# A change to a kernel

A Trainium2 kernel in raw Bass. Each change is traced through the code before it is run; then its result is given, and at the end why.

## The inputs

From the reference program:

~~~python
D_MODEL = 1024
BATCH = 1
SEQ = 512
DEPTH = 2
CHUNK = 64
Q_BLOCK = 128
HEAD_DIM = 64
D_MIX = D_MODEL
A_HEADS = 6
A_LEFT_CHUNKS = 8
A_REL_MAX = 128
A_NUM_REL = CHUNK + A_REL_MAX
B_HEADS = 5
IDX_HEADS = 8
IDX_DIM = 32
TOPK_MAX = 256
C_HEADS = 5
C_Q_RANK = 384
C_KV_RANK = 256
C_NOPE = 64
C_ROPE = 32
C_V = 64
D_FF = 2816
ROPE_THETA = 10000.0
EPS = 1e-6
NEG = -1e30
A_W = A_HEADS * HEAD_DIM
B_W = B_HEADS * HEAD_DIM
C_W = C_HEADS * C_V
IN_SIZES = (A_W, A_W, A_W, B_W, B_W, B_W, IDX_HEADS * IDX_DIM, IDX_DIM, IDX_HEADS,
            C_Q_RANK, C_KV_RANK, C_ROPE)
D_IN = 3 * A_W + 3 * B_W + IDX_HEADS * IDX_DIM + IDX_DIM + IDX_HEADS + C_Q_RANK + C_KV_RANK + C_ROPE
DEPTH_2 = 1
N_MEM = 256
FOX_HEADS = D_MODEL // HEAD_DIM
FOX_W = FOX_HEADS * HEAD_DIM
SB_HEADS = D_MODEL // HEAD_DIM
SB_W = SB_HEADS * HEAD_DIM
LRU_W = D_MODEL
LRU_BLOCKS = D_MODEL // HEAD_DIM
LRU_BW = LRU_W // LRU_BLOCKS
LRU_CONV = 4
LRU_C = 8.0
MEM_HEADS = 4
MEM_W = MEM_HEADS * MEM_HD
def setup_inputs(seed=0):
    out = dict(first_inputs(seed))
    for name, value in second_inputs(seed + 1).items():
        if name != "x":
            out[name + "_2"] = value
    return out
def setup_inputs(seed=0):
    import zlib
    import numpy as np
    out = dict(_drawn_inputs(seed))
    spreads = {}
    factors = {'ffn1_norm': 3.017,
     'mix_norm': 2.918,
     'a_rel_bias': 4.658,
     'c_q_norm': 8.0,
     'c_kv_norm': 8.0,
     'ffn2_norm': 3.848,
     'attn_norm_g_2': 6.161,
     'mem_norm_g_2': 8.0,
     'fox_q_norm_g_2': 8.0,
     'fox_k_norm_g_2': 8.0,
     'lru_conv_b_2': 4.781,
     'lru_b_a_2': 46.94,
     'lru_b_x_2': 40.879,
     'mem_q_norm_g_2': 8.0,
     'mem_k_norm_g_2': 8.0,
     'b_gate_2': 29.943,
     'ffn_norm_g_2': 14.202,
     'ffn_conv_b_2': 40.447}
    for name, (base, spread) in spreads.items():
        noise = np.random.default_rng([zlib.crc32(name.encode()), seed]).standard_normal(out[name].shape)
        drawn = base * np.exp(spread * noise) if base else spread * noise
        out[name] = __import__('jax').numpy.asarray(drawn.astype(out[name].dtype))
    for name, factor in factors.items():
        out[name] = (out[name] * factor).astype(out[name].dtype)
    return out
~~~

## The kernel

This version passes the check below. Parts that the changes do not touch are left out, as marked.

~~~python
from contextlib import ExitStack
import numpy as np
import concourse.bass as bass
from concourse import mybir
F32 = mybir.dt.float32
F32R = mybir.dt.float32r
ACT = mybir.ActivationFunctionType
ALU = mybir.AluOpType
P = 128
S = 512
D = 1024
KT = D // P
TT = S // P
LAYERS = 2
# ... lines 15 to 18 left out
NMEM = 256
# ... lines 20 to 29 left out
V_FFN1, V_MIX, V_CQ, V_CKV, V_FFN2, NVL = 0, 8, 16, 19, 21, 29
# ... lines 31 to 34 left out
U_GU, U_DN = 2 * FT, FT
# ... lines 36 to 40 left out
U_WO = U_UKV + 2
U_FFN2 = U_WO + KT
# ... lines 43 to 58 left out
U_UP2 = _u; _u += U_GU
# ... lines 60 to 62 left out
def build(nc, A, out, stage=99):
    ctx = ExitStack()
    def sem(name):
        return ctx.enter_context(nc.semaphore(name))
# ... lines 67 to 75 left out
    X = sb("x", [P, KT, S])
# ... lines 77 to 88 left out
    SG = sb("s_ring", [P, 2, S])
    GU = sb("gu_ring", [P, 2, S])
    T = sb("t_ring", [P, 2, 520])
    TMP = sb("tmp", [P, S])
    VL = sb("layer_vectors", [P, LAYERS, NVL])
    VC = sb("this_layers_vectors", [P, NVL])
    V2 = sb("block2_vectors", [P, NV2])
    RS = sb("root_mean_square", [P, 2, 8])
    RR = sb("its_reciprocal", [P, 2, 8])
# ... lines 98 to 104 left out
    B = [nc.alloc_psum_tensor(f"bank{i}", [P, S], F32) for i in range(8)]
    def c_block(i):
        return CON[:, i, :]
    raw_in = [sem(f"raw_in{i}") for i in range(RING)]
    w_hi = sem("w_hi")
# ... lines 110 to 116 stand in the diff
    nm_stat = sem("norm_summed")
    nm_rt = sem("norm_root")
    nm_rr = sem("norm_reciprocal")
# ... lines 120 to 126 stand in the diff
    gl_done = sem("gl_done")
    dn_done = sem("down_done")
    out_st = sem("out_stored")
    passed = sem("passed")
    def pass_wait(e):
        e.sem_inc(passed, 1)
# ... lines 133 to 136 left out
    def load(sp, q, c, dst, src):
        sp.wait_ge(w_lo, q * RING + (c + 1))
        pass_wait(sp)
        sp.dma_start(dst, src).then_inc(raw_in[slot(c)], 16)
    def load_cols(sp, q, c, w, c0, width=P):
        dst = raw_tile(c, KT, P)
        load(sp, q, c, dst if width == P else dst[:, :, 0:width],
             w[:, bass.ds(c0, width)].rearrange("(k p) c -> p k c", p=P))
    def hi(act, q, c):
# ... lines 146 to 149 left out
        act.activation(WH[:, slot(c), :], RAW[:, slot(c), :], ACT.Copy).then_inc(w_hi, 1)
    def lo(dve, q, c):
# ... lines 152 to 154 left out
        dve.tensor_tensor(WL[:, slot(c), :], RAW[:, slot(c), :], WH[:, slot(c), :].bitcast(F32),
                          ALU.subtract).then_inc(w_lo, 1)
    def products(pe, bank, c, cols, xh, xl, start=True, stop=True):
        return product3(pe, bank, WH[:, slot(c), cols], WL[:, slot(c), cols], xh, xl, start, stop)
    def product3(pe, bank, wh, wl, xh, xl, start, stop):
        pe.matmul(bank, wh, xh, start=start, stop=False)
        pe.matmul(bank, wl, xh, start=False, stop=False)
        return pe.matmul(bank, wh, xl, start=False, stop=stop)
    def split_ready(pe, q, c):
        pe.wait_ge(w_lo, q * RING + (c + 5))
    def norm_act(act, src, n, width, dim, t0, n0, ready, stat_bank, dst=None):
        act.drain()
        for k in range(n):
            ready(act, k)
            act.wait_ge(nm_stat, t0 + max(k + 1, 2))
            act.activation(SG[:, k % 2, 0:width], src(k), ACT.Square).then_inc(nm_sq, 1)
        act.wait_ge(nm_stat, t0 + (n + 2))
        act.activation(RS[:, 0, 0:width // P], stat_bank[:, 0:width // P], ACT.Sqrt,
                       bias=EPSC[:, 0:1], scale=1.0 / dim).then_inc(nm_rt, 1)
# ... lines 174 to 180 stand in the diff
            for t in range(width // P):
                last = pe.matmul(stat_bank[:, t:t + 1], SG[:, k % 2, t * P:(t + 1) * P], ONE[:, 0:1],
                                 start=(k == 0 and t == 0), stop=(k == n - 1), skip_group_check=True)
            last.then_inc(nm_stat, 1)
        pe.wait_ge(nm_rr, n0 + 1)
        for t in range(width // P):
# ... lines 187 to 208 stand in the diff
        return X[:, k, :]
    def ffn_sp(sp, q, c, wg, wu, wd):
# ... lines 211 to 215 left out
    def down_sp(sp, q, c, wd):
        def rows(qq, cc, k):
            load(sp, qq, cc, RAW[:, slot(cc), :], wd[bass.ds(k, P), :])
# ... lines 219 to 224 left out
    def down_split(split, e, q, c):
        split(e, q, c + AHEAD)
        with e.Fori(0, 4) as i:
            for t in range(4):
                split(e, q + i, c + 1 + t + AHEAD)
# ... lines 230 to 235 stand in the diff
                hi(act, q + i, c + 2 * t + AHEAD)
                act.wait_ge(w_used, (q + i) * RING + (c + 2 * t + 5))
                act.wait_ge(gu_done, j + 1)
                act.activation(SG[:, t, :], B[2 * t][:, :], ACT.Silu).then_inc(silu_done, 1)
                hi(act, q + i, c + 2 * t + 1 + AHEAD)
                act.wait_ge(gu_done, j + 3)
                act.activation(GH[:, i * 2 + t, :], GU[:, t, :], ACT.Copy).then_inc(gh_done, 1)
        down_split(hi, act, q + FT // 2, c)
    def ffn_dve(dve, q, c, f):
        with dve.Fori(0, FT // 2) as i:
            for t in range(2):
# ... lines 247 to 251 left out
                dve.wait_ge(gl_done, j + 1)
                dve.tensor_tensor(GU[:, t, :], SG[:, t, :], B[2 * t + 1][:, :], ALU.mult).then_inc(gu_done, 1)
        down_split(lo, dve, q + FT // 2, c)
    def x_update_dve(dve, f, scale, x0):
        for m in range(KT):
            dve.wait_ge(dn_done, f * KT + (m + 1))
            dve.scalar_tensor_tensor(x_tile(m), B[m][:, :], scale, x_tile(m), ALU.mult,
                                     ALU.add).then_inc(x_done, 1)
    def ffn_pool(pool, f):
        with pool.Fori(0, FT // 2) as i:
            for t in range(2):
                pool.wait_ge(gh_done, f * FT + i * 2 + (t + 1))
                pool.tensor_tensor(GL[:, i * 2 + t, :], GU[:, t, :], GH[:, i * 2 + t, :].bitcast(F32),
                                   ALU.subtract).then_inc(gl_done, 1)
    def ffn_pe(pe, q, c, f, h_ready):
        def tile(qq, cc, bank, ready=None):
            split_ready(pe, qq, cc)
            for k in range(KT):
                if ready:
                    ready(k)
# ... lines 272 to 284 stand in the diff
    def down_pe(pe, q, c, f):
        def rows(qq, cc, k, start=False, stop=False, order=range(KT)):
            split_ready(pe, qq, cc)
            for m in order:
                if start and m == 0:
                    pe.wait_ge(gu_done, f * FT + FT + 2)
                last = products(pe, B[m][:, :], cc, slice(m * P, (m + 1) * P), GH[:, k, :], GL[:, k, :],
# ... lines 292 to 294 left out
            if stop:
                pe.drain()
                pe.sem_inc(w_used, 1)
            else:
                last.then_inc(w_used, 1)
        pe.wait_ge(gl_done, f * FT + (FT - 1 + 2))
        rows(q, c, 0, start=True, order=[4, 5, 6, 7, 0, 1, 2, 3])
        pe.wait_ge(gl_done, f * FT + (FT + 2))
        pass_wait(pe)
# ... lines 304 to 319 left out
    CQH = g("c_q_hi", 42, [P, 3, S], F32R)
    CQL = g("c_q_lo", 48, [P, 3, S], F32R)
    CKH = g("c_kv_hi", 54, [P, 2, S], F32R)
    CKL = g("c_kv_lo", 58, [P, 2, S], F32R)
# ... lines 324 to 346 left out
    bm_ev = sem("bias_ready")
# ... lines 348 to 360 left out
    def item(unit, kind, dst, M=P, kt=KT, col=0, stride=P, scale=1.0, rows=None, cos=0, units=1):
# ... lines 362 to 396 left out
    def project_pe(pe, q, c, items, p0, r0, xh, xl, ready=None, width=S, hn0=0, post_ready=None):
        r = -1
        todo = {}
        for s in range(len(items) + 2):
            if s < len(items):
# ... lines 402 to 411 left out
                if unit_ends(items, s):
                    pe.drain()
                    pe.sem_inc(w_used, x["units"])
            if s - 2 >= 0 and s - 2 < len(items) and items[s - 2]["kind"] == "hnorm":
# ... lines 416 to 418 left out
                for t in range(width // P):
                    src = RR[:, rr % 2, t:t + 1].to_broadcast([P, P]) if nc_ == 1 else TMP[:, t * P:(t + 1) * P]
                    last = pe.transpose(B[4 + rr % 2][:, t * P:(t + 1) * P], src, c_block(C_ID))
                last.then_inc(post_mm, 1)
            if 1 <= s <= len(items) and items[s - 1]["kind"] not in ("copy", "skip"):
# ... lines 424 to 442 left out
                bank = B[4 + r % 2]
# ... lines 444 to 447 left out
                else:
                    src = T[0:M, r % 2, 0:S] if x["kind"] == "rope" else x["dst"][x["rows"]] \
# ... lines 450 to 453 left out
    def project_act(act, q, c, items, p0, r0, width=S, hn0=0, guard=None):
# ... lines 455 to 458 left out
        for s in range(len(items) + 1):
            if s < len(items):
# ... lines 461 to 463 left out
                M = x["M"]
                src = B[s % 4][0:M, 0:width]
                act.wait_ge(pj_mm, p0 + (s + 1))
                dst = x["dst"]
                if x["kind"] not in ("copy", "skip"):
                    r += 1
                if in_ring(x):
                    act.wait_ge(post_done, r0 + (r + 1))
                    dst = T[0:M, r % 2, 0:width]
                elif dst.shape[0] < M:
                    src = B[s % 4][x["rows"], 0:width]
# ... lines 475 to 494 left out
    def project_dve(dve, q, c, items, p0, r0, width=S, hn0=0):
        dve.drain()
        for s in range(len(items) + 2):
# ... lines 498 to 507 left out
            if 1 <= s <= len(items) and items[s - 1]["kind"] not in ("copy", "skip"):
# ... lines 509 to 522 left out
                bank = B[4 + r % 2]
                if x["kind"] == "v":
                    dve.tensor_copy(x["dst"], bank[:, 0:width // P * M].rearrange("p (t m) -> p t m", m=M)
                                    ).then_inc(post_done, 1)
# ... lines 527 to 529 left out
                src = T[0:M, r % 2, 0:S] if x["kind"] == "rope" else x["dst"][rows] \
                    if x["dst"].shape[0] == M else x["dst"]
                dst = x["dst"] if x["kind"] == "rope" else src
# ... lines 533 to 607 left out
    def step(i, width, qk, mask, v, out, group, kts=None):
# ... lines 609 to 611 left out
        for n, (h, low) in enumerate(heads):
# ... lines 613 to 642 left out
    def attend_pe(pe, steps, n0, y0, per_group=1, open_last=False, joined=False, hook=None):
# ... lines 644 to 680 left out
    def attend_act(act, steps, n0, y0, g0, y_of, per_group=1, open_last=False):
        act.drain()
        for n in range(len(steps) + 5):
            if n < len(steps):
                w = steps[n]["width"]
                act.wait_ge(smax_done, n0 + (n + 3))
# ... lines 687 to 689 left out
            if 2 <= n < len(steps) + 2:
                m = n - 2
                w = steps[m]["width"]
                act.wait_ge(tr_done, n0 + (m + 3))
                act.wait_ge(pv_done, n0 + (m + 1))
                act.activation(GU[:, m % 2, 0:w], B[2 + m % 2][:, 0:w], ACT.Copy).then_inc(pt_done, 1)
            group = take_heads(steps, n, open_last)
            if group is not None:
                act.wait_ge(o_done, g0 + (group + 1))
                for bank, dst_hi, dst_lo in y_of(group):
                    act.activation(dst_hi, B[bank][:, :], ACT.Copy).then_inc(y_hi, 1)
    def attend_dve(dve, steps, n0, y0, g0, y_of, per_group=1, open_last=False, hook=None):
        dve.drain()
        for n in range(len(steps) + 5):
            if n < len(steps):
# ... lines 705 to 708 left out
                dve.wait_ge(qk_done, n0 + (n + 1))
                dve.wait_ge(tr_done, n0 + (n + 1))
                pass_wait(dve)
# ... lines 712 to 714 left out
            if 1 <= n < len(steps) + 1:
                m = n - 1
                w = steps[m]["width"]
                dve.wait_ge(exp_done, n0 + (m + 1))
                dve.reciprocal(RSUM[:, m % 2:m % 2 + 1], SUM[:, m % 2:m % 2 + 1])
                dve.drain()
                dve.tensor_scalar(SG[:, m % 2, 0:w], SG[:, m % 2, 0:w], RSUM[:, m % 2:m % 2 + 1], None,
                                  ALU.mult).then_inc(nrm_done, 1)
            group = take_heads(steps, n, open_last)
            if group is not None:
                for a, (bank, dst_hi, dst_lo) in enumerate(y_of(group)):
                    dve.wait_ge(y_hi, y0 + (per_group * group + a + 1))
                    dve.tensor_tensor(dst_lo, B[bank][:, :], dst_hi.bitcast(F32), ALU.subtract).then_inc(y_lo, 1)
# ... lines 728 to 730 left out
    def bias_dma(pool, l, ext, r_ready):
        for h in range(6):
# ... lines 733 to 736 left out
            pass_wait(pool)
            pool.dma_start(T[:, h % 2, 0:S], bass.AP(ext.tensor, (l * 6 + h) * (5 * P), [[1, P], [1, S]])
                           ).then_inc(bm_in[h % 2], 16)
    def bias_pe(pe, l, h):
        pe.wait_ge(bm_in[h % 2], l * 48 + 16 * (h // 2 + 1))
        pe.wait_ge(bm_ev, l * 6 + (h + 1))
        pe.matmul(B[7][:, :], c_block(C_J), T[:, h % 2, 0:S], start=True, stop=True).then_inc(bm_mm, 1)
    def bias_dve(dve, l, h):
        dve.drain()
        dve.wait_ge(bm_mm, l * 6 + (h + 1))
        dve.tensor_tensor(BM[:, h % 2, :], B[7][:, :], MASK[:, :], ALU.add).then_inc(bm_ev, 1)
# ... lines 748 to 751 left out
    def out_pe(pe, q, c, x0, ready):
        for m in range(KT):
            split_ready(pe, q, c + m)
            if m >= 4:
                pe.wait_ge(x_done, x0 + (m - 3))
# ... lines 757 to 762 left out
    def out_dve(dve, q, c):
        dve.drain()
        for m in range(KT):
            lo(dve, q, c + m + AHEAD)
            dve.wait_ge(w_used, q * RING + (c + m + 5))
            dve.tensor_tensor(x_tile(m), B[m % 4][:, :], x_tile(m), ALU.add).then_inc(x_done, 1)
    QL = U_LAYER // RING
    N_T, N_N = 8 + 8 + 3 + 2 + 8, 5
# ... lines 771 to 773 left out
    def cq_tile(k):
        return CQR[:, k, :]
    def ckv_tile(k):
        return CKR0[:, :] if k == 0 else CKR1[:, :]
    cq_parts = (lambda k: CQH[:, k, :]), (lambda k: CQL[:, k, :])
    ckv_parts = (lambda k: CKH[:, k, :]), (lambda k: CKL[:, k, :])
    def wait_x(e, value):
        return lambda _, k: e.wait_ge(x_done, value + (k + 1))
# ... lines 782 to 788 left out
    def layer_act(act, l):
        q = l * QL
        norm_act(act, x_tile, KT, S, D, l * N_T, l * N_N, lambda e, k: e.wait_ge(x_done, l * XL + (k + 1)), B[0],
                 h_parts())
        ffn_act(act, q, 0, l * 2)
        norm_act(act, x_tile, KT, S, D, l * N_T + 8, l * N_N + 1,
                 lambda e, k: e.wait_ge(x_done, l * XL + (KT + k + 1)), B[0], h_parts())
        project_act(act, q, U_MIX, mix_items, l * N_ITEMS, l * N_POSTS)
        no_wait = lambda e, k: None
        norm_act(act, cq_tile, 3, S, 384, l * N_T + 16, l * N_N + 2, no_wait, B[6], cq_parts)
        norm_act(act, ckv_tile, 2, S, 256, l * N_T + 19, l * N_N + 3, no_wait, B[6], ckv_parts)
# ... lines 800 to 806 left out
        norm_act(act, x_tile, KT, S, D, l * N_T + 21, l * N_N + 4,
                 lambda e, k: e.wait_ge(x_done, l * XL + (2 * KT + k + 1)), B[4], h_parts())
        ffn_act(act, q, U_FFN2, l * 2 + 1)
# ... lines 810 to 825 stand in the diff
        def hook(e, n):
            if n % 4 == 2 and n // 4 + 1 < 6:
# ... lines 828 to 835 left out
        attend_dve(dve, c_steps, l * N_STEPS + N_A, l * 8, l * 8, layer_y, open_last=True, hook=hook_c)
        for _ in rounds:
# ... lines 838 to 882 stand in the diff
        def hook(e, n):
            if n % 4 == 1 and n // 4 + 1 < 6:
                bias_pe(e, l, n // 4 + 1)
        attend_pe(pe, a_steps, l * N_STEPS, l * 8, hook=hook)
        project_pe(pe, q, U_UQ, c_items, l * N_ITEMS + len(mix_items), l * N_POSTS + len(posts(mix_items)),
                   lambda k, s: (cq_parts if s < 5 else ckv_parts)[0](k),
                   lambda k, s: (cq_parts if s < 5 else ckv_parts)[1](k),
# ... lines 890 to 892 left out
        attend_pe(pe, c_steps, l * N_STEPS + N_A, l * 8, open_last=True)
# ... lines 894 to 900 stand in the diff
    MEMH = g("mem_hi", 16, [P, KT, NMEM], F32R)
    MEML = g("mem_lo", 32, [P, KT, NMEM], F32R)
    MEMK = g("mem_k", 48, [P, KT, NMEM])
    MEMV = g("mem_v", 56, [P, 2, D])
    MEMQT = g("mem_q", 64, [P, KT, S])
    MEMR = g("mem_raw", 80, [P, KT, NMEM])
# ... lines 907 to 928 left out
    mx_done = sem("branch_mixed")
# ... lines 930 to 954 left out
    lyl_done = sem("lru_y_lo")
# ... lines 956 to 958 left out
    cv_done = sem("ffn_conv_ready")
    C0, T0, N0 = BLOCK2, LAYERS * N_T, LAYERS * N_N
    P0, R0 = LAYERS * N_ITEMS, LAYERS * N_POSTS
    X0 = LAYERS * XL + KT
    mem_parts = (lambda k: MEMH[:, k, :]), (lambda k: MEML[:, k, :])
    def v2(col):
        return V2[:, col:col + 1]
# ... lines 966 to 996 left out
    mem_steps = [step(i, NMEM, [(MEMQT[:, 2 * h + a, i * P:(i + 1) * P], MEMK[:, 2 * h + a, :]) for a in range(2)],
                      MASK[:, 0:NMEM],
                      lambda kt, c, h=h: MEMV[:, kt, h * NMEM + c.start:h * NMEM + c.stop],
# ... lines 1000 to 1013 left out
    def branch_sp(sp, c, n):
        with sp.Fori(0, KT // 2) as i:
            for t in range(2):
# ... lines 1017 to 1022 stand in the diff
                hi(act, i, c + 2 * t + AHEAD)
                act.wait_ge(w_used, i * RING + (c + 2 * t + 5))
                act.wait_ge(mx_done, m + 1)
                act.activation(SG[:, t, :], B[2 * t][:, :], ACT.Sigmoid, bias=v2_at(i * 2 + (W_BG + n * KT + t))
                               ).then_inc(sg_done, 1)
                hi(act, i, c + 2 * t + 1 + AHEAD)
    def branch_dve(dve, c, b, n):
        dve.drain()
        with dve.Fori(0, KT // 2) as i:
            for t in range(2):
# ... lines 1033 to 1038 left out
                if b == 0:
                    dve.tensor_tensor(mixed, SG[:, t, :], B[2 * t + 1][:, :], ALU.mult).then_inc(mx_done, 1)
                else:
                    dve.tensor_tensor(GU[:, t, :], SG[:, t, :], B[2 * t + 1][:, :], ALU.mult).then_inc(mx_done, 1)
# ... lines 1043 to 1045 left out
    def branch_pe(pe, c, b, ready):
        hh, hl = h_parts()
        def tile(i, cc, bank, xh, xl):
            split_ready(pe, i, cc)
            for k in range(KT):
                last = products(pe, bank, cc, slice(k * P, (k + 1) * P), xh(k), xl(k), k == 0, k == KT - 1)
            last.then_inc(w_used, 1)
        ready(pe)
        pass_wait(pe)
        with pe.Fori(0, KT // 2) as i:
            for t in range(2):
# ... lines 1057 to 1059 left out
                pe.wait_ge(mx_done, m + 1)
# ... lines 1061 to 1068 left out
    def sb_pe(pe, s0, v0, y0):
        for n in range(len(sb_seq) + 6):
# ... lines 1071 to 1086 left out
            if n >= 3 and (n - 3) % 4 == 3 and (n - 3) < len(sb_seq):
# ... lines 1088 to 1096 left out
                if h % 2:
                    pe.drain()
                    pe.sem_inc(o_done, 1)
# ... lines 1100 to 1102 left out
    def sb_act(act, s0, v0, g0, y_of):
        act.drain()
        for n in range(len(sb_seq) + 9):
# ... lines 1106 to 1125 left out
            if group is not None:
                act.wait_ge(o_done, g0 + (group + 1))
                for bank, dst_hi, dst_lo in y_of(group):
                    act.activation(dst_hi, B[bank][:, :], ACT.Copy).then_inc(y_hi, 1)
    def sb_dve(dve, s0, y0, y_of):
        dve.drain()
        for n in range(len(sb_seq) + 9):
            if n < len(sb_seq):
# ... lines 1134 to 1138 left out
                dve.scalar_tensor_tensor(sb_span(SPL[:, h % 2, :], kt), B[n % 4][:, sb_cols(kt)], 0.0,
                                         SG[:, n % 2, 0:w], ALU.max, ALU.add).then_inc(sp_done, 1)
            group = sb_take(n)
            if group is not None:
                for bank, dst_hi, dst_lo in y_of(group):
                    dve.wait_ge(y_hi, y0 + (group + 1))
                    dve.tensor_tensor(dst_lo, B[bank][:, :], dst_hi.bitcast(F32), ALU.subtract).then_inc(y_lo, 1)
# ... lines 1146 to 1148 left out
    def sb_pool(pool, s0):
        for n, (h, kt) in enumerate(sb_seq):
            pool.wait_ge(sp_done, s0 + (n + 1))
            pass_wait(pool)
# ... lines 1153 to 1159 left out
    def lru_act(act, c):
        act.drain()
        with act.Fori(0, 4) as i:
            for t in range(2):
                hi(act, i, c + t + AHEAD)
                act.wait_ge(w_used, i * RING + (c + t + 5))
                act.activation(XP[:, t, 3:3 + S], B[t][:, :], ACT.Copy).then_inc(lx_done, 1)
# ... lines 1167 to 1183 left out
            for t in range(2):
                act.wait_ge(ly_done, i * 2 + (t + 1))
                act.activation(YH[:, i * 2 + t, :], GU[:, t, :], ACT.Copy).then_inc(lyh_done, 1)
    def lru_dve(dve, c):
# ... lines 1188 to 1213 left out
        dve.sem_inc(lam_d, 1)
        with dve.Fori(0, 4) as i:
# ... lines 1216 to 1237 left out
            for t in range(2):
# ... lines 1239 to 1243 left out
                dve.wait_ge(lyl_done, i * 2 + (t + 1))
                dve.tensor_tensor(GU[:, t, :], LR[:, t, :], LG[:, t, :], ALU.mult).then_inc(ly_done, 1)
    def lru_pool(pool):
        pool.wait_ge(cum_done, 2 * len(sb_seq))
        for name, dst in (("lru_w_a_2", BDA), ("lru_w_x_2", BDX)):
            pool.memset(dst[:, :, :], 0.0)
        pool.drain()
        with pool.Fori(0, 4) as i:
            pool.wait_ge(lr_done, i * 2 + 1)
            pass_wait(pool)
            for name, dst in (("lru_w_a_2", BDA), ("lru_w_x_2", BDX)):
                for b in range(2):
                    src = A[name].rearrange("(t two) d e -> two d t e", two=2)[b][:, bass.ds(i * 2, 2), :]
                    pool.dma_start(dst[64 * b:64 * b + 64, :, 64 * b:64 * b + 64], src).then_inc(bd_in, 16)
            for t in range(2):
                pool.wait_ge(lyh_done, i * 2 + (t + 1))
                pool.tensor_tensor(YL[:, i * 2 + t, :], GU[:, t, :], YH[:, i * 2 + t, :].bitcast(F32),
                                   ALU.subtract).then_inc(lyl_done, 1)
    def lru_pe(pe, c):
        hh, hl = h_parts()
        with pe.Fori(0, 4) as i:
# ... lines 1265 to 1272 left out
            for t in range(2):
# ... lines 1274 to 1277 left out
                pe.sem_inc(lr_done, 1)
    def up2_sp(sp, c):
        with sp.Fori(0, FT // 2) as i:
            for t in range(2):
# ... lines 1282 to 1287 stand in the diff
                hi(act, i, c + 2 * t + AHEAD)
                act.wait_ge(w_used, i * RING + (c + 2 * t + 5))
                act.wait_ge(cv_done, j + 1)
                act.activation(T[:, t, 2:2 + S], B[2 * t][:, :], ACT.Copy).then_inc(cg_done, 1)
                hi(act, i, c + 2 * t + 1 + AHEAD)
                act.wait_ge(cv_done, j + 3)
                act.activation(SG[:, t, :], SG[:, t, :], ACT.Silu).then_inc(silu_done, 1)
                act.wait_ge(gu_done, j + (f * FT + 3))
                act.activation(GH[:, i * 2 + t, :], GU[:, t, :], ACT.Copy).then_inc(gh_done, 1)
        down_split(hi, act, FT // 2, c)
    def up2_dve(dve, c, f):
        dve.memset(T[:, :, 0:2], 0.0)
        dve.drain()
        with dve.Fori(0, FT // 2) as i:
            for t in range(2):
# ... lines 1303 to 1305 left out
                dve.tensor_scalar(SG[:, t, :], T[:, t, 2:2 + S], v2_at(j + (W_FW + 2 * FT)), v2_at(j + W_FB),
                                  ALU.mult, ALU.add)
                for k in (1, 0):
                    dve.drain()
                    last = dve.scalar_tensor_tensor(SG[:, t, :], T[:, t, k:k + S], v2_at(j + (W_FW + k * FT)),
                                                    SG[:, t, :], ALU.mult, ALU.add)
                last.then_inc(cv_done, 1)
# ... lines 1313 to 1315 left out
                dve.wait_ge(gl_done, j + (f * FT + 1))
                dve.tensor_tensor(GU[:, t, :], SG[:, t, :], B[2 * t + 1][:, :], ALU.mult).then_inc(gu_done, 1)
# ... lines 1318 to 1335 stand in the diff
    FOX_C, SB_C = C0 + U_FOX, C0 + U_SB
    dram_f = nc.dram_tensor("forget_sums", (2, 16, S), F32, kind="Internal").ap()
    def block2_sp(sp):
        for m in range(16):
            load_cols(sp, 0, C0 + U_MEMKV + m, A["w_mem_kv_2"], m * P)
        for m in range(8):
            load_cols(sp, 0, C0 + U_MEMQ + m, A["w_in_2"], MEMQ + m * P)
        branch_sp(sp, C0 + U_BR["mem"], BRANCH["mem"])
        load_cols(sp, 0, C0 + U_FOXF, A["w_in_2"], FOXF, 16)
        for c, cols in ((FOX_C, (FOXQ, FOXK, FOXV)), (SB_C, (SBQ, SBK, SBV))):
            with sp.Fori(0, 2) as hb:
                for a, c0 in enumerate(cols):
                    for t in range(4):
                        load_cols(sp, hb * 3, c + 4 * a + t, A["w_in_2"], hb * (4 * P) + (c0 + t * P))
# ... lines 1350 to 1353 left out
        out_sp(sp, 0, C0 + U_OUT2, A["w_out_2"])
        up2_sp(sp, C0 + U_UP2)
        down_sp(sp, FT // 2, C0 + U_UP2, A["w_down_2"])
    def out_sp_last(sp):
        for m in range(KT):
            sp.wait_ge(x_done, X0 + KT + m + 1)
            sp.dma_start(out[m * P:(m + 1) * P, :], X[:, m, :]).then_inc(out_st, 16)
        sp.wait_ge(out_st, 16 * KT)
    def block2_act(act):
        norm_act(act, x_tile, KT, S, D, T0, N0, lambda e, k: e.wait_ge(x_done, X0 - KT + k + 1), B[0])
# ... lines 1364 to 1369 stand in the diff
        project_act(act, 0, C0 + U_MEMQ, memq_items, PQ, RQ, hn0=HQ)
        attend_act(act, mem_steps, SM, YM, GM, mem_y, per_group=2)
# ... lines 1372 to 1374 left out
        f = SG[0:16, 0, :]
        act.drain()
        act.activation(f, GU[0:16, 0, :], ACT.Abs)
# ... lines 1378 to 1382 left out
        pass_wait(act)
        with act.Fori(0, 2) as hb:
            project_act(act, hb * 3, FOX_C, fox_items, hb * 12 + PF, hb * 12 + RF, hn0=hb * 8 + HF_)
            attend_act(act, fox_steps, hb * 32 + SF, hb * 4 + YF, hb * 4 + GF, half_y(hb))
# ... lines 1387 to 1392 stand in the diff
        act.drain()
        act.activation(LT[:, 0, :], LT[:, 1, :], ACT.Exp, scale=-1.0).then_inc(lam_e, 1)
# ... lines 1395 to 1398 left out
        for k in range(KT):
            act.activation(HH[:, k, :], MIXED[:, k, :], ACT.Copy).then_inc(mh_done, 1)
        for m in range(KT):
            hi(act, 0, C0 + U_OUT2 + m + AHEAD)
        norm_act(act, x_tile, KT, S, D, T0 + 24, N0 + 3, lambda e, k: e.wait_ge(x_done, X0 + k + 1), B[4],
# ... lines 1404 to 1415 stand in the diff
        branch_dve(dve, C0 + U_BR["mem"], 0, BRANCH["mem"])
        lo(dve, 0, C0 + U_FOXF + AHEAD)
        y, f, s = GU[0:16, 0, :], GU[0:16, 1, :], TMP[0:16, :]
        dve.memset(FQ[:, :, :], 1.0)
        dve.memset(FK[:, :, :], 1.0)
        dve.memset(SG[0:16, 1, :], 1.0)
# ... lines 1422 to 1425 left out
        dve.scalar_tensor_tensor(s, y, 0.0, SG[0:16, 0, :], ALU.min, ALU.subtract)
        dve.drain()
        dve.tensor_tensor_scan(f, SG[0:16, 1, :], s, 0.0, ALU.mult, ALU.add)
        dve.drain()
        dve.tensor_scalar(s, f, -1.0, None, ALU.mult).then_inc(ff_f, 1)
# ... lines 1431 to 1441 left out
        dve.sem_inc(ml_done, 1)
        for k in range(KT):
            dve.wait_ge(mh_done, k + 1)
# ... lines 1445 to 1460 stand in the diff
        pool.wait_ge(ff_st, 32)
        with pool.Fori(0, 2) as hb:
            pool.wait_ge(pv_done, hb * 32 + (SF + 2))
            pass_wait(pool)
            for a, dst in enumerate((FQ, FK)):
                for c in range(2):
                    pool.dma_start(dst[a:P:32, c, :], dram_f[a, bass.ds(hb * 8 + 4 * c, 4), :]).then_inc(fq_in, 16)
# ... lines 1468 to 1474 stand in the diff
        h_of = (lambda k, s: hh(k)), (lambda k, s: hl(k))
        norm_pe(pe, KT, S, T0, N0, B[0], B[1])
# ... lines 1477 to 1483 stand in the diff
        attend_pe(pe, mem_steps, SM, YM, per_group=2)
# ... lines 1485 to 1492 left out
        pe.sem_inc(w_used, 1)
        pe.wait_ge(ff_y, 1)
        pass_wait(pe)
        with pe.Fori(0, 2) as hb:
# ... lines 1497 to 1499 left out
            pass_wait(pe)
            attend_pe(pe, fox_steps, hb * 32 + SF, hb * 4 + YF)
        branch_pe(pe, C0 + U_BR["fox"], 1, lambda e: e.wait_ge(y_lo, YS + 2))
        with pe.Fori(0, 2) as hb:
# ... lines 1504 to 1506 left out
            pass_wait(pe)
            sb_pe(pe, hb * 32, hb * 8, hb * 4 + YS)
        branch_pe(pe, C0 + U_BR["sb"], 2, lambda e: e.wait_ge(y_lo, YS + 8 + 2))
        lru_pe(pe, C0 + U_LRU)
# ... lines 1511 to 1522 stand in the diff
        with sp.Fori(0, LAYERS) as l:
            layer_sp(sp, l)
        block2_sp(sp)
# ... lines 1526 to 1536 stand in the diff
            layer_act(act, l)
        block2_act(act)
# ... lines 1539 to 1545 stand in the diff
        dve.memset(IND[:, :], 0.0)
        dve.memset(MASK[:, :], 0.0)
# ... lines 1548 to 1553 left out
        dve.sem_inc(setup, 1)
        for c in range(AHEAD):
            lo(dve, 0, c)
        with dve.Fori(0, LAYERS) as l:
            layer_dve(dve, l)
# ... lines 1559 to 1565 stand in the diff
        block2_pool(pool)
    @block.tensor
    def _(pe):
        for s, n in ((w_used, RING), (nm_stat, 2), (tr_done, 2), (pv_done, 2), (hn_st, 2), (sbv_done, 1), (lr_done, 1)):
            pe.sem_inc(s, n)
# ... lines 1571 to 1636 left out
~~~

## The check

Each version is built for the chip and then run in the instruction-level simulator with its race detector on. The run must end, and the outputs must be finite and agree with the reference within bounds. A version can fail by a data race, a semaphore race, a deadlock, NaN or inf, wrong values, a read of memory that it has not written, or a refusal by the build. The simulator fills memory that was never written with NaN and refuses most reads of bytes that still belong to an earlier tile. The race detector takes semaphore waits and drains, with what follows from them, as order. Queue order serves between TensorE's matmuls and transposes, except in the row-tile case below; on another engine it does not order a compute instruction's write after an earlier compute instruction's read, whatever the distance. It also counts as data races, when nothing orders them, two engines on one PSUM bank and 32-partition quadrant, reads included; two matmuls from different row tiles of one tiling mode into one bank and quadrant; and two Pool instructions in which different Q7 cores both read or both write the same 16 partitions, the cores being counted from each operand's start partition. A wait on an engine's compute instruction covers its earlier compute instructions. Most reads of SBUF or PSUM bytes last written under another tensor's name are refused, padding included.

## Change 1, to the kernel above

~~~diff
--- before.py
+++ after.py
@@ -110,7 +110,7 @@
     w_lo = sem("w_lo")
     w_used = sem("w_used")
     con_in = sem("con_in")
-    x_in = sem("x_in")
+    x_in = [sem(f"x_in{k}") for k in range(KT)]
     x_done = sem("x_done")
     setup = sem("setup")
     nm_sq = sem("norm_squared")
@@ -120,7 +120,8 @@
     nm_bc = sem("norm_broadcast")
     nm_hf = sem("norm_scaled")
     nm_hi = sem("norm_hi")
-    nm_lo = sem("norm_lo")
+    nm_lo_even = sem("norm_lo_even")
+    nm_lo_odd = sem("norm_lo_odd")
     silu_done = sem("silu_done")
     gu_done = sem("gu_done")
     gh_done = sem("gh_done")
@@ -174,7 +175,7 @@
         if dst is not None:
             for k in range(n):
                 act.wait_ge(nm_hf, t0 + (k + 1))
-                act.activation(dst[0](k), GU[:, k % 2, 0:width], ACT.Copy).then_inc(nm_hi, 1)
+                act.activation(dst[0](k), scaled_tile(k, n, width), ACT.Copy).then_inc(nm_hi, 1)
     def norm_pe(pe, n, width, t0, n0, stat_bank, bc_bank):
         for k in range(n):
             pe.wait_ge(nm_sq, t0 + (k + 1))
@@ -187,22 +188,42 @@
             last = pe.transpose(bc_bank[:, t * P:(t + 1) * P], RR[:, 0, t:t + 1].to_broadcast([P, P]),
                                 c_block(C_ID))
         last.then_inc(nm_bc, 1)
-    def norm_dve(dve, src, n, width, gain, t0, n0, bc_bank, in_place=False):
+    def scaled_tile(k, n, width):
+        return (SG if n == KT and k % 4 >= 2 else GU)[:, k % 2, 0:width]
+    def norm_dve(dve, src, n, width, gain, t0, n0, bc_bank, dst=None):
+        def low(k):
+            dve.wait_ge(nm_hi, t0 + (k + 1))
+            dve.tensor_tensor(dst[1](k), scaled_tile(k, n, width), dst[0](k).bitcast(F32),
+                              ALU.subtract).then_inc(nm_lo_even, 1)
         dve.drain()
         dve.wait_ge(nm_rt, n0 + 1)
         dve.reciprocal(RR[:, 0, 0:width // P], RS[:, 0, 0:width // P]).then_inc(nm_rr, 1)
+        if n < KT:
+            normed(dve, n0 - 1, 1)
         dve.wait_ge(nm_bc, n0 + 1)
         for k in range(n):
-            if not in_place:
-                dve.wait_ge(nm_lo, t0 + max(k + 1, 2))
-            dst = src(k) if in_place else GU[:, k % 2, 0:width]
-            dve.scalar_tensor_tensor(dst, src(k), gain(k), bc_bank[:, 0:width], ALU.mult,
+            scaled = scaled_tile(k, n, width) if dst else src(k)
+            ring = 4 if n == KT else 2
+            if dst and k >= ring:
+                normed(dve, n0, k - ring)
+            dve.scalar_tensor_tensor(scaled, src(k), gain(k), bc_bank[:, 0:width], ALU.mult,
                                      ALU.mult).then_inc(nm_hf, 1)
-    def norm_pool(pool, n, width, t0, dst):
-        for k in range(n):
+            if dst and k % 2:
+                low(k - 1)
+        if dst and n % 2:
+            low(n - 1)
+        padding(dve, nm_lo_even, (n + 1) // 2 if dst else 0)
+    def norm_pool(pool, n, t0, dst, width=S):
+        for k in range(1, n, 2):
             pool.wait_ge(nm_hi, t0 + (k + 1))
-            pool.tensor_tensor(dst[1](k), GU[:, k % 2, 0:width], dst[0](k).bitcast(F32),
-                               ALU.subtract).then_inc(nm_lo, 1)
+            pool.tensor_tensor(dst[1](k), scaled_tile(k, n, width), dst[0](k).bitcast(F32),
+                               ALU.subtract).then_inc(nm_lo_odd, 1)
+        padding(pool, nm_lo_odd, n // 2)
+    def padding(e, sem_, counted):
+        if counted < KT // 2:
+            e.sem_inc(sem_, KT // 2 - counted)
+    def normed(e, n0, k):
+        e.wait_ge(nm_lo_odd if k % 2 else nm_lo_even, n0 * (KT // 2) + (k // 2 + 1))
     def h_parts():
         return (lambda k: HH[:, k, :]), (lambda k: HL[:, k, :])
     def x_tile(k):
@@ -230,6 +251,7 @@
         for t in range(5):
             split(e, q, c + 17 + t + AHEAD)
     def ffn_act(act, q, c, f):
+        act.preload_act_table(ACT.Silu)
         with act.Fori(0, FT // 2) as i:
             for t in range(2):
                 j = f * FT + i * 2 + t
@@ -272,13 +294,11 @@
                 last = products(pe, bank, cc, slice(k * P, (k + 1) * P), HH[:, k, :], HL[:, k, :],
                                 k == 0, k == KT - 1)
             last.then_inc(w_used, 1)
-        h_ready(pe, KT - 1)
-        pass_wait(pe)
         with pe.Fori(0, FT // 2) as i:
             for t in range(2):
                 j = f * FT + i * 2 + t
                 pe.wait_ge(silu_done, j + 1)
-                tile(q + i, c + 2 * t, B[2 * t][:, :])
+                tile(q + i, c + 2 * t, B[2 * t][:, :], None if t else lambda k: h_ready(pe, k))
                 pe.wait_ge(gu_done, j + 1)
                 tile(q + i, c + 2 * t + 1, B[2 * t + 1][:, :])
         down_pe(pe, q + FT // 2, c, f)
@@ -810,16 +830,15 @@
     def layer_dve(dve, l):
         q = l * QL
         dve.tensor_copy(VC[:, :], VL[:, bass.ds(l, 1), :].rearrange("p a c -> p (a c)"))
-        norm_dve(dve, x_tile, KT, S, lambda k: VC[:, V_FFN1 + k:V_FFN1 + k + 1], l * N_T, l * N_N, B[1])
+        norm_dve(dve, x_tile, KT, S, lambda k: VC[:, V_FFN1 + k:V_FFN1 + k + 1], l * N_T, l * N_N, B[1], h_parts())
         ffn_dve(dve, q, 0, l * 2)
         x_update_dve(dve, l * 2, 0.5, 0)
-        norm_dve(dve, x_tile, KT, S, lambda k: VC[:, V_MIX + k:V_MIX + k + 1], l * N_T + 8, l * N_N + 1, B[1])
+        norm_dve(dve, x_tile, KT, S, lambda k: VC[:, V_MIX + k:V_MIX + k + 1], l * N_T + 8, l * N_N + 1, B[1], h_parts())
         dve.wait_ge(rope_in, l * 16 + 16)
         pass_wait(dve)
         project_dve(dve, q, U_MIX, mix_items, l * N_ITEMS, l * N_POSTS)
-        norm_dve(dve, cq_tile, 3, S, lambda k: VC[:, V_CQ + k:V_CQ + k + 1], l * N_T + 16, l * N_N + 2, B[7])
-        norm_dve(dve, ckv_tile, 2, S, lambda k: VC[:, V_CKV + k:V_CKV + k + 1], l * N_T + 19, l * N_N + 3, B[7])
-        dve.wait_ge(nm_lo, l * N_T + (21 + 2))
+        norm_dve(dve, cq_tile, 3, S, lambda k: VC[:, V_CQ + k:V_CQ + k + 1], l * N_T + 16, l * N_N + 2, B[7], cq_parts)
+        norm_dve(dve, ckv_tile, 2, S, lambda k: VC[:, V_CKV + k:V_CKV + k + 1], l * N_T + 19, l * N_N + 3, B[7], ckv_parts)
         score_dve(dve, l * N_SC)
         rounds = select_rounds(dve)
         bias_dve(dve, l, 0)
@@ -838,45 +857,46 @@
             pass
         attend_dve(dve, b_steps, l * N_STEPS + (N_A + N_C), l * 8, l * 8, layer_y)
         out_dve(dve, q, U_WO)
-        norm_dve(dve, x_tile, KT, S, lambda k: VC[:, V_FFN2 + k:V_FFN2 + k + 1], l * N_T + 21, l * N_N + 4, B[5])
+        norm_dve(dve, x_tile, KT, S, lambda k: VC[:, V_FFN2 + k:V_FFN2 + k + 1], l * N_T + 21, l * N_N + 4, B[5], h_parts())
         ffn_dve(dve, q, U_FFN2, l * 2 + 1)
         x_update_dve(dve, l * 2 + 1, 0.5, 0)
         dve.drain()
     def layer_pool(pool, l):
-        norm_pool(pool, KT, S, l * N_T, h_parts())
+        norm_pool(pool, KT, l * N_T, h_parts())
         ffn_pool(pool, l * 2)
         pool.wait_ge(dn_done, l * 16 + 8)
         pass_wait(pool)
         pool.dma_start(ROPE[:, :, :], A["rope"].rearrange("p (a s) -> p a s", s=S)).then_inc(rope_in, 16)
-        norm_pool(pool, KT, S, l * N_T + 8, h_parts())
+        norm_pool(pool, KT, l * N_T + 8, h_parts())
         pool.wait_ge(post_done, l * N_POSTS + (N_IK + 3))
         pass_wait(pool)
         for n in range(1, 4):
             pool.dma_start(IKT[32 * n:32 * n + 32, :], IKT[0:32, :]).then_inc(ik_in, 16)
-        norm_pool(pool, 3, S, l * N_T + 16, cq_parts)
-        norm_pool(pool, 2, S, l * N_T + 19, ckv_parts)
+        norm_pool(pool, 3, l * N_T + 16, cq_parts)
+        norm_pool(pool, 2, l * N_T + 19, ckv_parts)
         bias_dma(pool, l, A["bias_ext"],
                  lambda e: e.wait_ge(post_done, l * N_POSTS + (len(posts(mix_items)) + 2)))
         pool.wait_ge(smax_done, l * N_STEPS + (N_A + 2))
         pass_wait(pool)
         for h in range(1, 5):
             pool.tensor_copy(KC[64:96, h, :], KC[64:96, 0, :]).then_inc(kr_done, 1)
-        norm_pool(pool, KT, S, l * N_T + 21, h_parts())
+        norm_pool(pool, KT, l * N_T + 21, h_parts())
         ffn_pool(pool, l * 2 + 1)
     def layer_pe(pe, l):
         q = l * QL
         hh, hl = h_parts()
         norm_pe(pe, KT, S, l * N_T, l * N_N, B[0], B[1])
-        ffn_pe(pe, q, 0, l * 2, lambda e, k: e.wait_ge(nm_lo, l * N_T + (k + 3)))
+        ffn_pe(pe, q, 0, l * 2, lambda e, k: normed(e, l * N_N, k))
         norm_pe(pe, KT, S, l * N_T + 8, l * N_N + 1, B[0], B[1])
         project_pe(pe, q, U_MIX, mix_items, l * N_ITEMS, l * N_POSTS,
                    lambda k, s: hh(k), lambda k, s: hl(k),
-                   ready=lambda e, k: e.wait_ge(nm_lo, l * N_T + (8 + k + 3)))
+                   ready=lambda e, k: normed(e, l * N_N + 1, k))
         norm_pe(pe, 3, S, l * N_T + 16, l * N_N + 2, B[6], B[7])
         norm_pe(pe, 2, S, l * N_T + 19, l * N_N + 3, B[6], B[7])
         pe.wait_ge(post_done, l * N_POSTS + (len(posts(mix_items)) + 2))
         pe.wait_ge(ik_in, l * 48 + 48)
-        pe.wait_ge(nm_lo, l * N_T + (21 + 2))
+        for k in range(2):
+            normed(pe, l * N_N + 3, k)
         score_pe(pe, l * N_SC)
         pe.wait_ge(sc_rl, l * N_SC + (N_SC + 2))
         bias_pe(pe, l, 0)
@@ -894,7 +914,7 @@
         attend_pe(pe, b_steps, l * N_STEPS + (N_A + N_C), l * 8, joined=True)
         out_pe(pe, q, U_WO, l * XL + 2 * KT, lambda e, k: e.wait_ge(y_lo, l * 8 + (8 + 2)))
         norm_pe(pe, KT, S, l * N_T + 21, l * N_N + 4, B[4], B[5])
-        ffn_pe(pe, q, U_FFN2, l * 2 + 1, lambda e, k: e.wait_ge(nm_lo, l * N_T + (21 + k + 3)))
+        ffn_pe(pe, q, U_FFN2, l * 2 + 1, lambda e, k: normed(e, l * N_N + 4, k))
     MIXED = g("mixed", 0, [P, KT, S])
     YH = g("branch_hi", 16, [P, KT, S], F32R)
     YL = g("branch_lo", 32, [P, KT, S], F32R)
@@ -1017,6 +1037,7 @@
                 load_cols(sp, i, c + 2 * t, A["w_in_2"], i * (2 * P) + (GATE + n * D + t * P))
                 load_cols(sp, i, c + 2 * t + 1, A["w_branch_2"][n], i * (2 * P) + t * P)
     def branch_act(act, c, b, n):
+        act.preload_act_table(ACT.Sigmoid)
         with act.Fori(0, KT // 2) as i:
             for t in range(2):
                 m = i * 2 + (b * KT + t)
@@ -1282,6 +1303,7 @@
                 load_cols(sp, i, c + 2 * t, A["w_up_2"], i * (2 * P) + t * P)
                 load_cols(sp, i, c + 2 * t + 1, A["w_up_2"], i * (2 * P) + (FF + t * P))
     def up2_act(act, c, f):
+        act.preload_act_table(ACT.Silu)
         with act.Fori(0, FT // 2) as i:
             for t in range(2):
                 j = i * 2 + t
@@ -1318,18 +1340,18 @@
         down_split(lo, dve, FT // 2, c)
     def up2_pe(pe, c, f, h_ready):
         hh, hl = h_parts()
-        def tile(i, cc, bank):
+        def tile(i, cc, bank, ready=None):
             split_ready(pe, i, cc)
             for k in range(KT):
+                if ready:
+                    ready(k)
                 last = products(pe, bank, cc, slice(k * P, (k + 1) * P), hh(k), hl(k), k == 0, k == KT - 1)
             last.then_inc(w_used, 1)
-        h_ready(pe, KT - 1)
-        pass_wait(pe)
         with pe.Fori(0, FT // 2) as i:
             for t in range(2):
                 j = i * 2 + t
                 pe.wait_ge(cg_done, j + 1)
-                tile(i, c + 2 * t, B[2 * t][:, :])
+                tile(i, c + 2 * t, B[2 * t][:, :], None if t else lambda k: h_ready(pe, k))
                 pe.wait_ge(gu_done, j + (f * FT + 1))
                 tile(i, c + 2 * t + 1, B[2 * t + 1][:, :])
         down_pe(pe, FT // 2, c, f)
@@ -1364,6 +1386,8 @@
         act.wait_ge(nm_hf, T0 + KT)
         act.sem_inc(nm_hi, KT)
         norm_act(act, x_tile, KT, S, D, T0 + 8, N0 + 1, lambda e, k: None, B[0], h_parts())
+        for k in (KT - 2, KT - 1):
+            normed(act, N0 + 1, k)
         norm_act(act, lambda k: MEMR[:, k, :], KT, NMEM, D, T0 + 16, N0 + 2,
                  lambda e, k: e.wait_ge(mem_in, 16), B[0], mem_parts)
         project_act(act, 0, C0 + U_MEMKV, memkv_items, PM, RM, width=NMEM, hn0=HM)
@@ -1387,6 +1411,7 @@
         branch_act(act, C0 + U_BR["fox"], 1, BRANCH["fox"])
         with act.Fori(0, 2) as hb:
             project_act(act, hb * 3, SB_C, sb_items, hb * 12 + PS, hb * 4 + RB)
+            act.preload_act_table_set("natural_log_exp_and_others")
             sb_act(act, hb * 32, hb * 8, hb * 4 + GS, half_y(hb))
         branch_act(act, C0 + U_BR["sb"], 2, BRANCH["sb"])
         act.activation(LT[:, 1, :], V2[:, W_LAM:W_LAM + 8], ACT.Abs)
@@ -1404,12 +1429,12 @@
                  h_parts())
         up2_act(act, C0 + U_UP2, 4)
     def block2_dve(dve):
-        norm_dve(dve, x_tile, KT, S, lambda k: v2(W_FINAL + k), T0, N0, B[1], in_place=True)
-        norm_dve(dve, x_tile, KT, S, lambda k: v2(W_ATTN + k), T0 + 8, N0 + 1, B[1])
+        norm_dve(dve, x_tile, KT, S, lambda k: v2(W_FINAL + k), T0, N0, B[1])
+        norm_dve(dve, x_tile, KT, S, lambda k: v2(W_ATTN + k), T0 + 8, N0 + 1, B[1], h_parts())
         dve.tensor_scalar(V2[:, W_FQ:W_FQ + 1], V2[:, W_FQ:W_FQ + 1], 0.125, None, ALU.mult)
         dve.tensor_scalar(V2[:, W_MQ:W_MQ + 2], V2[:, W_MQ:W_MQ + 2], 0.0625, None, ALU.mult)
         dve.tensor_copy(MASK[:, S - P:S], c_block(C_CAUSAL))
-        norm_dve(dve, lambda k: MEMR[:, k, :], KT, NMEM, lambda k: v2(W_MEM + k), T0 + 16, N0 + 2, B[1])
+        norm_dve(dve, lambda k: MEMR[:, k, :], KT, NMEM, lambda k: v2(W_MEM + k), T0 + 16, N0 + 2, B[1], mem_parts)
         project_dve(dve, 0, C0 + U_MEMKV, memkv_items, PM, RM, width=NMEM, hn0=HM)
         project_dve(dve, 0, C0 + U_MEMQ, memq_items, PQ, RQ, hn0=HQ)
         attend_dve(dve, mem_steps, SM, YM, GM, mem_y, per_group=2)
@@ -1445,16 +1470,15 @@
             dve.tensor_tensor(HL[:, k, :], MIXED[:, k, :], HH[:, k, :].bitcast(F32), ALU.subtract
                               ).then_inc(ml_done, 1)
         out_dve(dve, 0, C0 + U_OUT2)
-        norm_dve(dve, x_tile, KT, S, lambda k: v2(W_FFN + k), T0 + 24, N0 + 3, B[5])
+        norm_dve(dve, x_tile, KT, S, lambda k: v2(W_FFN + k), T0 + 24, N0 + 3, B[5], h_parts())
         up2_dve(dve, C0 + U_UP2, 4)
         x_update_dve(dve, 4, 1.0, 0)
     def block2_pool(pool):
         pool.wait_ge(dn_done, 4 * KT)
         pool.dma_start(MEMR[:, :, :], A["memT"].rearrange("(k p) s -> p k s", p=P)).then_inc(mem_in, 16)
-        pool.wait_ge(nm_hi, T0 + KT)
-        pool.sem_inc(nm_lo, KT)
-        norm_pool(pool, KT, S, T0 + 8, h_parts())
-        norm_pool(pool, KT, NMEM, T0 + 16, mem_parts)
+        padding(pool, nm_lo_odd, 0)
+        norm_pool(pool, KT, T0 + 8, h_parts())
+        norm_pool(pool, KT, T0 + 16, mem_parts, NMEM)
         pool.wait_ge(ff_f, 1)
         pool.dma_start(dram_f[0], GU[0:16, 1, :]).then_inc(ff_st, 16)
         pool.dma_start(dram_f[1], TMP[0:16, :]).then_inc(ff_st, 16)
@@ -1468,7 +1492,7 @@
         with pool.Fori(0, 2) as hb:
             sb_pool(pool, hb * 32)
         lru_pool(pool)
-        norm_pool(pool, KT, S, T0 + 24, h_parts())
+        norm_pool(pool, KT, T0 + 24, h_parts())
         ffn_pool(pool, 4)
     def block2_pe(pe):
         hh, hl = h_parts()
@@ -1477,7 +1501,7 @@
         norm_pe(pe, KT, S, T0 + 8, N0 + 1, B[0], B[1])
         norm_pe(pe, KT, NMEM, T0 + 16, N0 + 2, B[0], B[1])
         project_pe(pe, 0, C0 + U_MEMKV, memkv_items, PM, RM, lambda k, s: mem_parts[0](k),
-                   lambda k, s: mem_parts[1](k), ready=lambda e, k: e.wait_ge(nm_lo, T0 + 16 + k + 3),
+                   lambda k, s: mem_parts[1](k), ready=lambda e, k: normed(e, N0 + 2, k),
                    width=NMEM, hn0=HM)
         project_pe(pe, 0, C0 + U_MEMQ, memq_items, PQ, RQ, *h_of, hn0=HQ)
         pe.wait_ge(post_done, RF + 2)
@@ -1511,12 +1535,11 @@
         branch_pe(pe, C0 + U_BR["lru"], 3, lambda e: e.wait_ge(lyl_done, KT + 2))
         out_pe(pe, 0, C0 + U_OUT2, X0, lambda e, k: e.wait_ge(ml_done, k + 2))
         norm_pe(pe, KT, S, T0 + 24, N0 + 3, B[4], B[5])
-        up2_pe(pe, C0 + U_UP2, 4, lambda e, k: e.wait_ge(nm_lo, T0 + 24 + k + 3))
+        up2_pe(pe, C0 + U_UP2, 4, lambda e, k: normed(e, N0 + 3, k))
     block = ctx.enter_context(nc.Block())
     credits = {}
     @block.sync
     def _(sp):
-        sp.dma_start(X[:, :, :], A["xT"].rearrange("(k p) s -> p k s", p=P)).then_inc(x_in, 16)
         sp.dma_start(CON[:, :, :], A["con"].rearrange("p (c f) -> p c f", f=P)).then_inc(con_in, 16)
         sp.dma_start(VL[:, :, :], A["vl"].rearrange("l p c -> p l c")).then_inc(con_in, 16)
         sp.dma_start(V2[:, :], A["v2"]).then_inc(con_in, 16)
@@ -1526,11 +1549,15 @@
         out_sp_last(sp)
     @block.scalar
     def _(act):
+        for k in range(KT):
+            act.dma_start(X[:, k, :], A["xT"][k * P:(k + 1) * P, :]).then_inc(x_in[k], 16)
         for s, n in ((silu_done, 2), (pj_ev, 4), (sc_rl, 2), (pt_done, 2), (sg_done, 2), (wt_done, 4),
                      (lx_done, 4), (cg_done, 2)):
             act.sem_inc(s, n)
-        act.wait_ge(x_in, 16)
         act.wait_ge(setup, 1)
+        for k in range(KT):
+            act.wait_ge(x_in[k], 16)
+            act.sem_inc(x_done, 1)
         for c in range(AHEAD):
             hi(act, 0, c)
         with act.Fori(0, LAYERS) as l:
@@ -1539,7 +1566,7 @@
     @block.vector
     def _(dve):
         for s, n in ((w_lo, RING), (gu_done, 2), (post_done, 2), (sc_acc, 2), (smax_done, 2), (y_lo, 2),
-                     (bm_ev, 1), (x_done, KT), (mx_done, 2), (cv_done, 2)):
+                     (bm_ev, 1), (mx_done, 2), (cv_done, 2)):
             dve.sem_inc(s, n)
         dve.memset(ONE[:, :], 1.0)
         dve.memset(EPSC[:, :], EPS)
@@ -1559,7 +1586,7 @@
         block2_dve(dve)
     @block.gpsimd
     def _(pool):
-        for s, n in ((nm_lo, 2), (gl_done, 2), (lyl_done, 2)):
+        for s, n in ((gl_done, 2), (lyl_done, 2)):
             pool.sem_inc(s, n)
         with pool.Fori(0, LAYERS) as l:
             layer_pool(pool, l)
~~~

### Trace

1. The diff, hunk by hunk.
- `x_in` becomes eight semaphores; `nm_lo` becomes `nm_lo_even` and `nm_lo_odd`.
- `norm_act` copies from `scaled_tile`: GU[0], GU[1], SG[0], SG[1] by k%4 when n == KT, GU only otherwise.
- `norm_dve` takes the even low parts; `norm_pool` keeps the odd ones; `padding` and `normed` are new.
- Table preloads in `ffn_act`, `branch_act`, `up2_act` and before `sb_act`.
- `ffn_pe` and `up2_pe` move `h_ready` into the first tile of each loop trip.
- `layer_dve` loses `wait_ge(nm_lo, l*N_T+23)`; `layer_pe` gets two `normed` waits.
- `block2_act` gains `normed(act, N0+1, 6 and 7)`; `block2_pool` loses `wait_ge(nm_hi, T0+KT)` and pads by 4.
- X loads move to ScalarE, which also supplies the 8 first `x_done` counts; the `nm_lo` credit goes.

2. Counts. Each norm adds 4 to each semaphore: even (n+1)//2 plus padding, odd n//2 plus padding. For n=8: 4+0 and 4+0. For n=3: 2+2 and 1+3. For n=2: 1+3 and 1+3. In-place norm: 0+4 and 0+4. Norm n0 therefore starts from 4·n0, as `normed` assumes. With N_N=5, layer 1 starts at 20 and N0=10 at 40.

3. Deadlock in `norm_dve`, n=8, norm 0? Order: scale 0, 1, low(0), scale 2, 3, low(2), then k=4 waits even≥1 (low(0)), k=5 waits odd≥1 (Pool tile 1, needs `nm_hi`≥2), low(4), k=6 waits even≥2, k=7 odd≥2, low(6). Every awaited increment depends only on `nm_hf` counts already issued. For n=3: k=2 waits even≥base+1, met by low(0), then `low(n - 1)`. No cycle forms.

4. Ring reuse. Scale 4 overwrites GU[0]; readers were ScalarE's copy of tile 0 and low(0). The wait on low(0) covers both, since low(0) waited on `nm_hi`≥1. Tile 5 over GU[1]: Pool's tile 1 likewise. Tiles 6 and 7 over SG[0], SG[1]: low(2) and Pool's tile 3. low(k) reads VectorE's own scale k, ordered through `nm_hf` and `nm_hi`.

5. First SG write by VectorE (k=2). SG held the squares read by TensorE's statistic matmuls. ScalarE waits `nm_stat, t0 + (n + 2)` before the Sqrt, and VectorE waits `nm_rt`. That chain orders the write. SG is F32 like GU, under its own name, written by scale k before ScalarE reads it.

6. Next SG writers after an 8-tile norm; the last readers are low(6) on SG[0] and Pool's tile 7 on SG[1]. In `ffn_act` the Silu into SG[0] waits `w_used` for the first tile, whose matmuls follow `h_ready(pe, k)` for k=0..7, so even≥base+4 and odd≥base+4 precede it. After the mix norm TensorE holds `ready` waits; their placement and ScalarE's ring writes sit in left-out lines of `project_pe` and `project_act`. In block 2 the in-place norm N0 has no SG readers besides TensorE. Norm N0+2's squares follow `normed(act, N0+1, 6)` (even≥48) and `(…, 7)` (odd≥48), which are exactly those two readers. VectorE's GU writes in N0+2 follow `nm_rt`, behind those waits. `up2_dve`'s SG writes wait in left-out lines; the printed chain `cg_done`, `w_used`, `h_ready` exists upstream.

7. `h_ready` inside `Fori`. The values do not depend on i, so later trips pass at once; the lambda is called during `tile`, with its own k. The removed `pass_wait(pe)` increments `passed`, on which no printed line waits.

8. Small norms, GU reuse. Norm cq (index 2) calls `normed(dve, 1, 1)`: odd≥5, only tile 1 of the mix norm. GU[1] was last read by Pool's tile 5 (odd=7). TensorE waited for those in the projection, and `nm_bc` of cq comes from a later transpose, so the write is covered. Norm ckv calls `normed(dve, 2, 1)`: odd≥9, cq tile 1, which frees GU[1]. GU[0] was last read by low(2) of cq; `dve.drain()` at the head of `norm_dve` orders it.

9. Padding against pending low parts. `padding` is `e.sem_inc` straight after an engine instruction, with no drain. The Trainium skill, PSUM — Partial Sum Buffer, states that a sequencer-only increment waits only for earlier instructions to be dispatched, so it can fire while they are in flight. Can padding meet a wait meant for the data?

10. Pool, layer 0, norm cq. Odd stands at 8 (Pool's wait `post_done` precedes). Pool waits `nm_hi`≥18, issues tile 1 with `.then_inc(nm_lo_odd, 1)`, then `sem_inc(nm_lo_odd, 3)`. VectorE's wait in ckv is odd≥9. Two histories reach it: tile 1 completing (8→9), or the padding first (8→11). Nothing orders the two increments. VectorE's own history does not include tile 1's completion: low(2) waited only on `nm_hi`≥19. In the second history scale 1 of ckv overwrites GU[1] under Pool's read.

11. Norm ckv, base 12. TensorE waits even≥13 and odd≥13. VectorE issues low(0) with +1 and then pads by 3; Pool issues tile 1 and pads by 3. On the even side the drain has settled cq at 12, so the padding alone gives 15≥13 before CKL[0] is written. On the odd side Pool has no drain between cq and ckv; the padding again passes 13 without CKL[1]. In cq VectorE's padding of 2 follows low(2) in flight, with no foreign waiter there. These waits replaced `wait_ge(nm_lo, 23)`, which counted only completed subtractions.

12. The dropped VectorE wait before `score_dve` ordered Pool's last GU[1] read. What `score_dve` writes is left out; it can only inherit order through TensorE's odd≥13 wait from step 11.

13. Block 2 padding. Pool pads odd 40→44 after `dn_done`≥32 and its own `gl_done` work; norm 9's odd tiles were awaited by TensorE earlier. VectorE pads even after instructions that increment `nm_hf` only. Later waits need ≥45, which padding alone cannot reach.

14. X loads. Each tile has its own semaphore, a [128, 512] copy from the ScalarE queue. ScalarE waits 16 and then adds 1 to `x_done`, eight times, before any VectorE increment. ScalarE itself waits `x_done`≥k+1; VectorE's reads of X follow `nm_rt`. The count stays 8 at the start.

15. Preloads. Each loads a table ahead of a loop using that function; `natural_log_exp_and_others` is a set named in the Trainium skill, ScalarE: Activation LUTs. How the builder treats the two preload calls, the Trainium skill does not say; they touch no buffer.

16. Weighing. The 8-tile norms, X loads and block 2 close. The fault lies in the small norms of layer 0: odd≥9 on VectorE, then even≥13 and odd≥13 on TensorE, each satisfiable by the undrained padding or by the subtraction. The wait is met before the unordered GU[1] and CKL accesses that depend on it, so the semaphore race should be reported first, with a data race on GU[1] as second candidate. A pass would need the simulator to hold `sem_inc` behind the engine's earlier instruction, which the kernel's own drain-then-`sem_inc` pairs speak against. The forecast is a semaphore race.

Verdict before the run: it fails with a semaphore race (chance of passing: 22 in 100).

### Result

The version failed with a semaphore race.

~~~text
SemaphoreRace: DVE (I-5694) waits for semaphore $126 norm_lo_odd >= 9, which can be met by Pool (I-8946) (incremented it to 9) and also by Pool (I-8947) (incremented it to 12): on hardware the wait may pass after either.
~~~

## Trying a fix

Step 10 found it: Pool's I-8946, the cq tile 1 subtraction, gives 9, and I-8947, the undrained padding, gives 12, so VectorE's I-5694 may pass early. A drain inside `padding` orders every padding after its counted increments, on both engines, including those of step 11.

~~~diff
--- before.py
+++ after.py
@@ -222,4 +222,5 @@
     def padding(e, sem_, counted):
         if counted < KT // 2:
+            e.drain()
             e.sem_inc(sem_, KT // 2 - counted)
     def normed(e, n0, k):
~~~

With the drain, the padding to 12 follows the subtraction that gives 9, and the later waits for 13 need all of cq's increments plus ckv's own. Every total stays at 4 per norm and semaphore. The drains wait only for work already issued, so no cycle appears. The remaining risk is a data race that this report hid, most likely in the left-out lines of `score_dve` or `up2_dve`, now that SG also holds scaled tiles. Chance of passing: 70 in 100.

The patched version passed the check.

The run confirms that the drain closes the reported race and that the check finds no other fault behind it; the patched version was not run on a chip. It is a true cure. The report showed only the Pool side, and VectorE's drain was not tested alone. Padding with `counted` 0 now drains too, which is more order than needed. The forecast's risk rested on left-out lines.

## Why change 1 failed

An increment that a wait does not count, but with which its count can be reached in place of an increment that it counts, is safe only when it is ordered after the wait or after the increments that the wait counts. A bare `sem_inc` is not ordered after the engine instruction in front of it; a drain between the two orders it.

Before the change, each `nm_lo` increment in the layers, after the starting credit, sat on a subtraction. In layer 0 VectorE's ckv waits stood at 21: 2 credits and 19 completed subtractions.

The trace in hindsight. Steps 9 and 10 decided it: the padding has no drain, and it can reach the awaited count by itself. The 8→11 of step 10 is the order with the padding first; the counts in the message are those of the simulated order.

Step 11 is false in "`wait_ge(nm_lo, 23)`, which counted only completed subtractions": 23 is 21 subtractions plus the credit `(nm_lo, 2)`.

The result settles the doubt of step 16: the check does not hold `sem_inc` behind the engine's earlier instruction. The patched version still lacks the VectorE wait of step 12 and keeps the preloads of step 15, so the check objects to neither.

Steps 6, 8 and 12 rested on left-out lines.

To carry over. When a change pads a semaphore with a bare `sem_inc`, check for each wait whether its count can be reached with the padding in place of an increment that the wait counts. If it can, the padding must be ordered after those increments, by a drain or a wait, or after the wait itself.
